# Two transformer layers with attention, pooling mixer and gated feed-forward

A Trainium2 kernel in raw Bass, and a series of changes to it. Each change is traced through the code, then its result is given.

The kernel streams weights in numbered chunks through a ring of `RING` = 4 slots: the sync program loads `raw`, a high part goes to `wh`, the remainder `raw` minus `wh` goes to `wl`, and the tensor engine forms three products per block into PSUM banks. Counting semaphores carry each chunk: `loaded[j]` for the load, `high_split` for `wh`, `low_split` for `wl`, and `used` when the matmuls have read the slot. The scalar engine writes most of `wh`, the vector engine writes it for the first six rounds of `in1`, and the gpsimd program writes `wl`. Around this stream the engines run two layers of input projections, attention, output projection, a gated feed-forward and norms, with further semaphores for every hand-over. The gate-up phases and the tensor engine's down phases use hardware loops whose trip index enters most of the awaited counts.

## The inputs

The reference program's inputs, by name, type and shape:

~~~text
x: float32 [1, 512, 1024]
norm_mix_pre: float32 [1, 1024]
w_in: float32 [1, 1024, 1536]
q_norm_a: float32 [1, 64]
k_norm_a: float32 [1, 64]
sink_b: float32 [1, 8]
group_norm_a: float32 [1, 512]
group_norm_b: float32 [1, 512]
w_out: float32 [1, 1024, 1024]
norm_mix_post: float32 [1, 1024]
norm_ffn_pre: float32 [1, 1024]
w_gate: float32 [1, 1024, 2816]
w_up: float32 [1, 1024, 2816]
w_down: float32 [1, 2816, 1024]
norm_ffn_post: float32 [1, 1024]
norm1_g_2: float32 [1, 1024]
w_in_2: float32 [1, 1024, 2056]
b_forget_2: float32 [1, 8]
w_pool_2: float32 [1, 4, 128, 128]
pool_scale_2: float32 [1, 512]
w_out_2: float32 [1, 1024, 1024]
norm2_g_2: float32 [1, 1024]
w_gate_2: float32 [1, 1024, 2816]
w_up_2: float32 [1, 1024, 2816]
w_down_2: float32 [1, 2816, 1024]
final_g_2: float32 [1024]
~~~

## The kernel

This version passes the check below. Parts that the changes do not touch are left out, as marked.

~~~python
from contextlib import ExitStack
import numpy as np
import concourse.bass as bass
from concourse import mybir
F32 = mybir.dt.float32
F32R = mybir.dt.float32r
BF16 = mybir.dt.bfloat16
ACT = mybir.ActivationFunctionType
ALU = mybir.AluOpType
P = 128
S = 512
D = 1024
KT = D // P
HD = 64
HALF = HD // 2
QB = S // P
FF = 2816
FT = FF // P
EPS = 1e-6
SCALE = HD ** -0.5
ROPE_THETA = 10000.0
WINDOWS = (2, 4, 8, 16)
MASKED = -1e30
RING = 4
CH = 8
IN1_VECTOR = 6
SPLIT = 5
PR = 4
PT = 3
TURN = 7
VALUES = 9
VECTOR_LAST, GPSIMD_LAST = (0, 1, 2, 3, 4), (5, 6, 7)
DOWN = (8, 8, 6)
# ... lines 34 to 37 left out
PHASES = [("in1", len(IN1), 1), ("out1", KT, 1), ("gu1", 2 * FT, 1), ("down1", KT, len(DOWN)),
# ... lines 39 to 45 left out
CHUNKS = _c
COLS = {}
# ... lines 48 to 53 left out
NCOLS = _o
NMATS = 5
def key_range(kind, q):
    return {"full": (0, QB), "causal": (0, q + 1), "window": (max(q - 1, 0), min(q + 2, QB))}[kind]
def query_range(kind, kb):
    qs = [q for q in range(QB) if key_range(kind, q)[0] <= kb < key_range(kind, q)[1]]
    return qs[0], qs[-1] + 1
# ... lines 61 to 64 left out
def build(nc, x_in, w_in, wpool_in, cols_in, mats_in, rope_in, out):
    ctx = ExitStack()
    with ctx:
        def sem(name):
            return ctx.enter_context(nc.semaphore(name))
        base = (nc.sbuf_base + 31) // 32 * 32
        KB = 1024
        top = [base]
        def place(name, shape, dt=F32, at=None):
            n = 4 if dt != BF16 else 2
            for d in shape[1:]:
                n *= d
            if at is None:
                at = top[0]
                top[0] += (n + 31) // 32 * 32
            return nc.alloc_sbuf_tensor_at(name, list(shape), dt, offset=at)
# ... lines 81 to 141 left out
        banks = [ctx.enter_context(nc.psum_tensor(f"bank{i}", [P, S], F32)) for i in range(8)]
        def col(name, i=0, rows=slice(0, P)):
            return cols[rows, COLS[name] + i:COLS[name] + i + 1]
# ... lines 145 to 160 left out
        def link(eng, name, ins):
            links[name] += 1
            ins.then_inc({"v": v_link, "a": a_link}[name], 1)
            eng.wait_ge({"v": v_link, "a": a_link}[name], links[name])
        class Norm:
            def __init__(self, name):
                self.squared = sem(name + "_squared")
                self.added = sem(name + "_added")
                self.summed = sem(name + "_summed")
                self.ready = sem(name + "_ready")
        class Split:
            def __init__(self, name):
                self.high = sem(name + "_high")
                self.low = sem(name + "_low")
# ... lines 175 to 181 left out
        x_final_g = sem("x_final_gpsimd")
        def over_chunks(eng, lo, hi, step):
            a, b = -(-lo // RING) * RING, hi // RING * RING
            if b - a < 2 * RING:
                a = b = hi
            for c in range(lo, a):
                step(0, c, c % RING)
            if b > a:
                with eng.Fori(0, (b - a) // RING) as i:
                    for j in range(RING):
                        step(i, a + j, j)
            for c in range(b, hi):
                step(0, c, c % RING)
        def act_split(act, c, i=0, per=RING):
            if c >= CHUNKS:
                return
            j = c % RING
            act.wait_ge(loaded[j], (16 * per // RING) * i + 16 * (c // RING + 1))
            if c >= RING:
                act.wait_ge(used, per * i + (c + 1 - RING))
            act.activation(wh[:, j, :, :], raw[:, j, :, :], ACT.Copy).then_inc(high_split, 1)
        def slot_wait(eng, c):
            eng.wait_ge(low_split, c + 1)
        class InPhase:
            def __init__(self, name, tiles, norm, h, kh, kl, vh, vl):
                self.name, self.tiles, self.norm, self.h = name, tiles, norm, h
                self.kh, self.kl, self.vh, self.vl = kh, kl, vh, vl
                self.c0, self.t0 = CHUNK0[name], TILE0[name]
                self.swapped = sem(name + "_swapped")
                self.sq_ready = sem(name + "_head_squares")
                self.aux = sem(name + "_aux")
                self.rh_ready = sem(name + "_head_ln")
                self.rh_exped = sem(name + "_head_rms")
                self.worked = sem(name + "_worked")
                self.fin = Split(name + "_split")
                self.mix = Split(name + "_pool_split")
                self.log = sem(name + "_log")
                self.rotated = sem(name + "_rotated")
                self.scaled = sem(name + "_scaled")
                n = len(tiles)
                self.roped = [m for m in range(n) if "rope" in tiles[m][0]]
                self.normed = [m for m in range(n) if tiles[m][0] == "norm_rope"]
                self.exp_slot = self.normed[-1] + 2 if self.normed else None
                self.lag = {m: 1 if tiles[m][0] == "plain" else
                            self.exp_slot + 1 + self.normed.index(m) - m if tiles[m][0] == "norm_rope" else 2
                            for m in range(n)}
                self.fins = [m for s in range(n + 3) for m in range(n) if m + self.lag[m] == s]
# ... lines 229 to 245 left out
            def aux_index(self, what):
                return self.aux_order.index(what)
            def aux_bank(self, what):
                return banks[4 + self.aux_index(what) % 2]
            def fin_count(self, m):
                return self.fins.index(m) + 1
# ... lines 252 to 264 left out
        def products(pe, bank, slot, blocks, ah, al, k0, first, last):
            for n, b in enumerate(blocks):
                k = k0 + n
                pe.matmul(bank[:, :], wh[:, slot, b, :], ah[:, k, :], start=first and n == 0, stop=False)
                pe.matmul(bank[:, :], wh[:, slot, b, :], al[:, k, :], start=False, stop=False)
                ins = pe.matmul(bank[:, :], wl[:, slot, b, :], ah[:, k, :], start=False,
                                stop=last and n == len(blocks) - 1)
            return ins
        def bank_free(pe, t, i=0):
            if t >= 4:
                pe.wait_ge(bank_read, 4 * i + (t - 3))
# ... lines 276 to 293 left out
        EARLY = [(k, j) for k in range(SPLIT) for j in range(4)] + [(k, 0) for k in range(SPLIT, KT)]
        START = [(k, j) for a, b in ((0, 4), (4, 6), (6, 8)) for j in range(2) for k in range(a, b)]
        def rest_of_first_group(pe, c0, t0, j):
            products(pe, banks[(t0 + j) % 4], (c0 + j) % RING, range(SPLIT, KT), hh, hl, SPLIT, False, True)\
                .then_inc(used, 1)
        def sum_squares(pe, norm, n_added, source, bank, last=None):
            pe.wait_ge(norm.added, n_added)
            ins = pe.matmul(bank[:, :], ones[:, :], source[:, :], start=True, stop=last is None)
            if last is not None:
                pe.wait_ge(norm.squared, n_added + 1)
                ins = pe.matmul(bank[:, :], ones[:, :], last, start=False, stop=True)
            ins.then_inc(norm.summed, 1)
        def pe_in(pe, ph):
            n = len(ph.tiles)
            for m in range(n + 4):
# ... lines 309 to 319 left out
                for what in ph.aux_at[m]:
                    kind, tile = what
                    a = ph.aux_index(what)
                    if a >= 2:
# ... lines 324 to 326 left out
                        elif k2 == "norm_rope":
                            pe.wait_ge(ph.rh_ready, ph.normed.index(t2) + 1)
                        elif k2 == "v":
                            pe.wait_ge(ph.fin.low, ph.fin_count(t2))
# ... lines 331 to 337 left out
                    elif kind == "norm_rope":
                        pe.wait_ge(ph.sq_ready, ph.normed.index(tile) + 1)
                        pe.matmul(bank[:, :], headmean[:, :], squares[ph.normed.index(tile) % 2][:, :], start=True, stop=True).then_inc(ph.aux, 1)
                    elif kind == "v":
                        pe.wait_ge(bank_read, ph.t0 + tile + 1)
# ... lines 343 to 353 left out
        def aux_count(ph, what):
            return len([w for w in ph.aux_order[:ph.aux_index(what) + 1] if w[0] != "sumsq"])
        def vec_in(v, ph):
            n = len(ph.tiles)
            finished = 0
            for m in range(n + 5):
                if finished:
                    v.wait_ge(ph.fin.low, finished)
                if m < n:
# ... lines 363 to 365 left out
                    rows = slice(0, 8) if kind == "forget" else slice(0, P)
                    v.wait_ge(used, ph.c0 + m + 1)
                    if m == 0:
                        v.wait_ge(ph.norm.ready, 1)
                    if m >= 2 and ph.tiles[m - 2][0] == "v":
                        v.wait_ge(ph.aux, aux_count(ph, ("v", m - 2)))
                    if m >= 2 and ph.tiles[m - 2][0] == "norm_rope":
                        v.wait_ge(ph.sq_ready, ph.normed.index(m - 2) + 1)
                    v.tensor_tensor(ta[rows, m % 2, :], banks[(ph.t0 + m) % 4][rows, :], rstd[rows, :], ALU.mult)\
                        .then_inc(bank_read, 1)
                    if ph is in1 and m < IN1_VECTOR:
                        c = ph.c0 + m + RING
                        v.wait_ge(high_split, c)
                        v.wait_ge(loaded[c % RING], 16 * (c // RING + 1))
                        v.tensor_copy(wh[:, c % RING, :, :], raw[:, c % RING, :, :]).then_inc(high_split, 1)
                if 0 <= m - 1 < n:
                    vec_work(v, ph, m - 1)
                for f in range(n):
                    if f + ph.lag[f] == m:
                        vec_finish(v, ph, f)
                        finished += 1
                if 0 <= m - 4 < n and ph.tiles[m - 4][0] == "pool":
                    g = ph.tiles[m - 4][2]
                    v.wait_ge(ph.mix.high, g + 1)
                    v.scalar_tensor_tensor(ml[:, 4 + g, :], ph.aux_bank(("pool", m - 4))[:, :], col("pool_scale", g),
                                           mh[:, 4 + g, :].bitcast(F32), ALU.mult, ALU.subtract).then_inc(ph.mix.low, 1)
        def vec_work(v, ph, m):
            kind, what, i = ph.tiles[m]
            r = m % 2
            if kind in ("rope", "norm_rope"):
                v.wait_ge(bank_read, ph.t0 + m + 1)
                if ph.roped.index(m) == 0:
                    v.wait_ge(rope_loaded, 16)
                table = 0 if kind == "norm_rope" else 2
                if kind == "norm_rope":
                    ins = v.scalar_tensor_tensor(tb[:, r, :], ta[:, r, :], col("k_norm" if what == "k" else "q_norm"),
                                                 rope[:, table, :], ALU.mult, ALU.mult)
                else:
                    ins = v.tensor_tensor(tb[:, r, :], ta[:, r, :], rope[:, table, :], ALU.mult)
                v.wait_ge(ph.swapped, 4 * (ph.roped.index(m) + 1))
                link(v, "v", ins)
                link(v, "v", v.tensor_tensor(sw[:, r, :], sw[:, r, :], rope[:, table + 1, :], ALU.mult))
                if kind == "rope":
                    v.tensor_tensor(tb[:, r, :], tb[:, r, :], sw[:, r, :], ALU.add).then_inc(ph.worked, 1)
                else:
                    idx = ph.normed.index(m)
                    v.tensor_tensor(nrope[:, idx, :], tb[:, r, :], sw[:, r, :], ALU.add).then_inc(ph.rotated, 1)
                    v.wait_ge(ph.rotated, idx + 1)
            elif kind == "pool":
                if ph.pools.index(m):
                    v.wait_ge(ph.worked, ph.worked_order_count(ph.pools[ph.pools.index(m) - 1]))
                v.wait_ge(bank_read, ph.t0 + m + 1)
                w = WINDOWS[i]
                src, step = ta[:, r, :], 1
                dst = [tb, sw]
                turn = 0
                while step < w:
                    o = dst[turn][:, r, :]
                    v.tensor_copy(o[:, 0:step], src[:, 0:step]).then_inc(v_link, 1)
                    links["v"] += 1
                    link(v, "v", v.tensor_tensor(o[:, step:S], src[:, step:S], src[:, 0:S - step], ALU.add))
                    src, step, turn = o, 2 * step, 1 - turn
                v.tensor_tensor(acc[:, 0:w], src[:, 0:w], cols[:, COLS["inv_count"]:COLS["inv_count"] + w], ALU.mult)\
                    .then_inc(v_link, 1)
                links["v"] += 1
                link(v, "v", v.scalar_tensor_tensor(tb[:, r, w:S], src[:, w:S], 1.0 / w, ta[:, r, w:S], ALU.mult, ALU.subtract))
                v.tensor_tensor(tb[:, r, 0:w], acc[:, 0:w], ta[:, r, 0:w], ALU.subtract).then_inc(ph.worked, 1)
            elif kind == "forget":
                v.wait_ge(bank_read, ph.t0 + m + 1)
                z, l, c = ta[0:8, r, :], sw[0:8, r, :], tb[0:8, r, :]
                link(v, "v", v.tensor_scalar(z, z, col("b_forget", 0, slice(0, 8)), None, ALU.add))
                v.scalar_tensor_tensor(l, z, -1.0, z, ALU.mult, ALU.max).then_inc(ph.log, 1)
                v.wait_ge(ph.log, 3)
                link(v, "v", v.tensor_scalar(z, z, 0.0, None, ALU.min))
                link(v, "v", v.tensor_tensor_scan(c, z, l, 0.0, ALU.add, ALU.subtract))
                v.tensor_scalar(c, c, -1.0 / SCALE, None, ALU.mult).then_inc(ph.worked, 1)
        def vec_finish(v, ph, m):
            kind, what, i = ph.tiles[m]
            r = m % 2
            high, low = ph.dest(m)
            if kind == "norm_rope":
                idx = ph.normed.index(m)
            v.wait_ge(ph.fin.high, ph.fin_count(m))
            if kind == "forget":
                v.wait_ge(cs_zeroed, 1)
            if kind == "plain":
                for a, b in ((0, HD), (HD, P)):
                    own, other = slice(a, b), slice(HD - a, P - a)
                    if what == "q":
                        dst, high = ((mh, ml)[a > 0][other, i, :], (mh, ml)[a > 0][own, i, :])
                    else:
                        dst, high = kl2[own, i, :], (k0, k1)[a > 0][own, i, :]
                    ins = v.tensor_tensor(dst, ta[own, r, :], high.bitcast(F32), ALU.subtract)
                    if a == 0:
                        ins.then_inc(ph.half, 1)
                        v.wait_ge(ph.half, ph.plains.index(m) + 1)
                ins.then_inc(ph.fin.low, 1)
                return
            if kind == "v":
                src = ph.aux_bank(("v", m))[:, :]
            elif kind == "plain":
                src = ta[:, r, :]
            elif kind == "forget":
                src = tb[0:8, r, :]
            elif kind == "norm_rope":
                src = nrope[:, idx, :]
            else:
                src = tb[:, r, :]
            v.tensor_tensor(low, src, high.bitcast(F32), ALU.subtract).then_inc(ph.fin.low, 1)
        def act_in(act, ph):
            n = len(ph.tiles)
            for m in range(n + 5):
                if m == 0:
                    act_rstd(act, ph.norm, ph.aux_bank(("sumsq", -1)), rstd, D)
                if m < n:
# ... lines 481 to 489 left out
                    if kind == "norm_rope":
                        idx = ph.normed.index(m)
                        if idx >= 2:
                            act.wait_ge(ph.aux, aux_count(ph, ("norm_rope", ph.normed[idx - 2])))
                        act.activation(squares[idx % 2][:, :], ta[:, r, :], ACT.Square).then_inc(ph.sq_ready, 1)
                if m - 1 >= 0 and m - 1 < n and ph.tiles[m - 1][0] == "forget":
                    l = sw[0:8, (m - 1) % 2, :]
# ... lines 497 to 505 left out
                if m == ph.exp_slot:
                    act.wait_ge(ph.rh_ready, len(ph.normed))
                    for idx in range(len(ph.normed)):
                        act.activation(nrms[:, idx, :], nrms[:, idx, :], ACT.Exp, scale=-0.5).then_inc(ph.rh_exped, 1)
                for f in range(n):
                    if f + ph.lag[f] == m:
                        act_finish(act, ph, f)
                if m < n and (ph is in2 or m >= IN1_VECTOR):
                    if ph is in1 and m == IN1_VECTOR:
                        act.wait_ge(high_split, ph.c0 + m + RING)
                    act_split(act, ph.c0 + m + RING)
                if 0 <= m - 4 < n and ph.tiles[m - 4][0] == "pool":
# ... lines 518 to 521 left out
        def act_finish(act, ph, m):
# ... lines 523 to 538 left out
            elif kind == "norm_rope":
                act.wait_ge(ph.scaled, ph.normed.index(m) + 1)
                src = nrope[:, ph.normed.index(m), :]
            else:
# ... lines 543 to 547 left out
        def worked_order_count(ph, m):
            return ph.worked_order.index(m) + 1
        InPhase.worked_order_count = worked_order_count
        def act_rstd(act, norm, bank, dst, count):
            act.wait_ge(norm.summed, 1)
            link(act, "a", act.activation(dst[:, :], bank[:, :], ACT.Ln, bias=col("eps"), scale=1.0 / count))
            act.activation(dst[:, :], dst[:, :], ACT.Exp, scale=-0.5).then_inc(norm.ready, 1)
# ... lines 555 to 570 left out
        def tile_of(ph, what, i):
            return next(m for m in range(len(ph.tiles)) if ph.tiles[m][1:] == (what, i))
        def pe_attention(pe, at, extra):
            ph = at.ph
            for n in range(at.n + VALUES):
                if n < at.n:
                    pe_scores(pe, at, n)
                if TURN <= n < at.n + TURN:
                    pe_turn(pe, at, n - TURN)
                if n >= VALUES:
                    pe_values(pe, at, n - VALUES)
                for f in extra.get(n, ()):
                    f()
        def pe_scores(pe, at, n):
# ... lines 585 to 587 left out
            if n == 0:
                pe.wait_ge(bank_read, ph.t0 + len(ph.tiles))
            if j == 0:
                m = max(ph.fin_count(tile_of(ph, "q", qt)), ph.fin_count(tile_of(ph, "k", kt)))
# ... lines 592 to 614 left out
        def pe_turn(pe, at, n):
            kind = at.heads[n // 4][0]
            kb, s = n % 4, n // 4
            q0, q1 = query_range(kind, kb)
            pe.wait_ge(at.normed, 4 * s + q1)
            if n == 0 or n == 1:
                pe.wait_ge(at.ph.fin.low, len(at.ph.tiles))
                if at.ph.pools:
                    pe.wait_ge(at.ph.mix.low, len(at.ph.pools))
            if n >= 2:
                pe.wait_ge(at.pt.low, n - 1)
# ... lines 626 to 644 left out
        def vec_attention(v, at, extra):
            for n in range(at.n + VALUES + 1):
                if n < at.n:
# ... lines 648 to 655 left out
                    v.tensor_scalar(pr[:, s % PR, j, lo * P:hi * P], banks[n % 4][:, lo * P:hi * P], -SCALE, init,
                                    ALU.mult, ALU.min, accum_out=negm[:, c]).then_inc(at.maxed, 1)
                if TURN <= n < at.n + TURN:
                    k = n - TURN
                    q0, q1 = query_range(at.heads[k // 4][0], k % 4)
                    v.wait_ge(at.pt.high, k + 1)
                    v.tensor_tensor(ptl[:, k % PT, q0 * P:q1 * P], banks[4 + k % 2][:, q0 * P:q1 * P],
                                    pth[:, k % PT, q0 * P:q1 * P].bitcast(F32), ALU.subtract).then_inc(at.pt.low, 1)
                if 1 <= n <= at.n:
                    k = n - 1
# ... lines 666 to 684 left out
        def act_attention(act, at, extra):
            for n in range(at.n + VALUES + 1):
# ... lines 687 to 694 left out
                if n < at.n:
# ... lines 696 to 699 left out
                    act.wait_ge(at.maxed, n + 1)
                    p = pr[:, s % PR, j, lo * P:hi * P]
                    act.activation(p, p, ACT.Exp, bias=negm[:, c], scale=-1.0, accum_out=rsum[:, c]).then_inc(at.exped, 1)
                    if kind == "window" and j == QB - 1:
# ... lines 704 to 714 left out
        def pool_attention(g, at):
            for n in range(at.n):
                kind = at.heads[n // 4][0]
                lo, hi = key_range(kind, n % 4)
                p = pr[:, (n // 4) % PR, n % 4, lo * P:hi * P]
                g.wait_ge(at.inverted, n + 1)
                g.tensor_scalar(p, p, rden[:, n % 8:n % 8 + 1], 1.0, ALU.mult, ALU.mult).then_inc(at.normed, 1)
        def act_square(act, norm, k, src, ring=sw):
            if k >= 2:
                act.wait_ge(norm.added, k - 1)
            act.activation(ring[:, k % 2, :], src, ACT.Square).then_inc(norm.squared, 1)
        def add_square(eng, norm, k, dst, ring=sw):
            eng.wait_ge(norm.squared, k + 1)
            if k == 0:
                eng.tensor_copy(dst[:, :], ring[:, 0, :]).then_inc(norm.added, 1)
            else:
                eng.wait_ge(norm.added, k)
                eng.tensor_tensor(dst[:, :], dst[:, :], ring[:, k % 2, :], ALU.add).then_inc(norm.added, 1)
        def vec_take(v, name, per, norm, mixed):
            c0, t0 = CHUNK0[name], TILE0[name]
            for d in range(KT):
                v.wait_ge(norm.squared, d + 1)
                v.tensor_copy(mixed[:, d, :], banks[(t0 + d) % 4][:, :]).then_inc(bank_read, 1)
                if d < KT - 1:
                    add_square(v, norm, d, acc)
        def act_take(act, name, per, norm, mixed):
            for d in range(KT):
                for p in range(per):
                    if (name, d, p) != ("down1", 0, 0):
                        act_split(act, CHUNK0[name] + per * d + p + RING)
                act.wait_ge(used, CHUNK0[name] + per * (d + 1))
                act_square(act, norm, d, banks[(TILE0[name] + d) % 4][:, :])
        def vec_post(v, norm, mixed, post, x_new, h, pre):
            v.wait_ge(norm.ready, 1)
            for k in range(KT + 1):
                if k < KT:
                    link(v, "v", v.scalar_tensor_tensor(ta[:, k % 2, :], mixed[:, k, :], col(post, k), rstd[:, :],
                                                        ALU.mult, ALU.mult))
                    v.tensor_tensor(xres[:, k, :], xres[:, k, :], ta[:, k % 2, :], ALU.add).then_inc(x_new, 1)
                if k >= 1:
                    vec_h_low(v, k - 1, h, pre)
        def vec_h_low(v, k, h, pre):
            v.wait_ge(h.high, k + 1)
            v.scalar_tensor_tensor(hl[:, k, :], xres[:, k, :], col(pre, k), hh[:, k, :].bitcast(F32),
                                   ALU.mult, ALU.subtract).then_inc(h.low, 1)
        def act_h(act, k, x_new, h, pre, norm, before=0):
            act.wait_ge(x_new, before + k + 1)
            act.activation(hh[:, k, :], xres[:, k, :], ACT.Copy, scale=col(pre, k)).then_inc(h.high, 1)
            act_square(act, norm, k, xres[:, k, :])
        class GateUp:
            def __init__(self, name):
                self.c0, self.t0 = CHUNK0[name], TILE0[name]
                self.silu = sem(name + "_silu")
                self.product = sem(name + "_product")
                self.up = sem(name + "_up")
                self.hidden = Split(name + "_hidden")
        gu1, gu2 = GateUp("gu1"), GateUp("gu2")
        def pe_gate_up(pe, gu, h, norm):
            def group(i):
                for j in range(4):
                    slot = (gu.c0 + j) % RING
                    pe.wait_ge(low_split, 4 * i + gu.c0 + j + 1)
                    bank_free(pe, gu.t0 + j, i)
                    products(pe, banks[(gu.t0 + j) % 4], slot, range(KT), hh, hl, 0, True, True).then_inc(used, 1)
            first_group(pe, gu.c0, gu.t0, h, EARLY)
            rest_of_first_group(pe, gu.c0, gu.t0, 1)
            sum_squares(pe, norm, KT, acc, banks[5])
            for j in (2, 3):
                rest_of_first_group(pe, gu.c0, gu.t0, j)
            with pe.Fori(1, FT // 2) as i:
                group(i)
        def vec_gate_up(v, gu, norm):
            v.wait_ge(norm.ready, 1)
            with v.Fori(0, FT // 2) as i:
                for r in range(2):
                    f = 2 * i + r
                    v.wait_ge(used, gu.c0 + 4 * i + 2 * r + 1)
                    v.tensor_tensor(ta[:, r, :], banks[(gu.t0 + 2 * r) % 4][:, :], rstd[:, :], ALU.mult).then_inc(bank_read, 1)
                    v.wait_ge(used, gu.c0 + 4 * i + 2 * r + 2)
                    v.tensor_tensor(sw[:, r, :], banks[(gu.t0 + 2 * r + 1) % 4][:, :], rstd[:, :], ALU.mult)\
                        .then_inc(bank_read, 1)
                    v.wait_ge(gu.silu, f + 1)
                    v.wait_ge(bank_read, gu.t0 + 4 * i + 2 * r + 2)
                    v.tensor_tensor(tb[:, r, :], tb[:, r, :], sw[:, r, :], ALU.mult).then_inc(gu.product, 1)
                    v.wait_ge(gu.hidden.high, f + 1)
                    v.tensor_tensor(gl[:, f, :], tb[:, r, :], gh[:, f, :].bitcast(F32), ALU.subtract)\
                        .then_inc(gu.hidden.low, 1)
        def act_gate_up(act, gu):
            with act.Fori(0, FT // 2) as i:
                for r in range(2):
                    f = 2 * i + r
                    act.wait_ge(bank_read, gu.t0 + 4 * i + 2 * r + 1)
                    act.activation(tb[:, r, :], ta[:, r, :], ACT.Silu).then_inc(gu.silu, 1)
                    act.wait_ge(gu.product, f + 1)
                    act_split(act, gu.c0 + RING + 2 * r + 1, i)
                    act.activation(gh[:, f, :], tb[:, r, :], ACT.Copy).then_inc(gu.hidden.high, 1)
                    act_split(act, gu.c0 + RING + 2 * r + 2, i)
        def pe_down(pe, name, gu):
            c0, t0 = CHUNK0[name], TILE0[name]
            per = len(DOWN)
            with pe.Fori(0, KT // 4) as i:
                for d in range(4):
                    bank_free(pe, t0 + d, i)
                    k0 = 0
                    for p in range(per):
                        cj = per * d + p
                        slot = (c0 + cj) % RING
                        pe.wait_ge(low_split, c0 + 4 * per * i + cj + 1)
                        pe.wait_ge(gu.hidden.low, k0 + DOWN[p])
                        products(pe, banks[(t0 + d) % 4], slot, range(DOWN[p]), gh, gl, k0, p == 0, p == per - 1)\
                            .then_inc(used, 1)
                        k0 += DOWN[p]
        def pe_out_tile(pe, name, k, first, ready):
            c0, t0 = CHUNK0[name], TILE0[name]
            ready()
            for j in range(4):
                if first:
                    slot_wait(pe, c0 + j)
                    bank_free(pe, t0 + j)
                products(pe, banks[(t0 + j) % 4], (c0 + j) % RING, [k], mh, ml, k, first, False)
        def pe_out(pe, name, order, ready, done=0, between=None):
            c0, t0 = CHUNK0[name], TILE0[name]
            for n in range(done, 6):
                if n == 2 and between:
# ... lines 839 to 850 left out
        def taken_by(kind, i):
            position = max(h for h in range(len(HEADS1)) if HEADS1[h][0] == kind and HEADS1[h][1] % 4 == i)
            return 4 * position + QB + VALUES, position + 1
        def act_group(act, ready_sem, count, norm, k, src, ring):
            act.wait_ge(ready_sem, count)
            act_square(act, norm, k, src[:, k, :], ring)
        def vec_group_scale(v, norm, g, i, src, r):
            k = 4 * g + i
            if i == 0:
                v.wait_ge(norm.ready, 1)
            if i >= 2:
                v.wait_ge(mixsplit1.low, k - 1)
            v.scalar_tensor_tensor(ta[:, i % 2, :], src[:, i, :], col("group", k), r[:, :], ALU.mult, ALU.mult)\
                .then_inc(group_scaled, 1)
        def vec_group_low(v, g, i):
            k = 4 * g + i
            v.wait_ge(mixsplit1.high, k + 1)
            v.tensor_tensor(ml[:, k, :], ta[:, i % 2, :], mh[:, k, :].bitcast(F32), ALU.subtract).then_inc(mixsplit1.low, 1)
        def act_group_norm(act, g, i):
            k = 4 * g + i
            act.wait_ge(group_scaled, k + 1)
            act.activation(mh[:, k, :], ta[:, i % 2, :], ACT.Copy).then_inc(mixsplit1.high, 1)
# ... lines 873 to 875 left out
        SUM_A = at1.n
        block = ctx.enter_context(nc.Block())
        @block.sync
        def _(sp):
            sp.dma_start(cols[:, :], cols_in).then_inc(cols_loaded, 16)
            for i in range(4):
                sp.dma_start(raw[:, i, :, :], w_in[i]).then_inc(loaded[i], 16)
                sp.dma_start(xres[:, 2 * i:2 * i + 2, :], x_in[:, 2 * i:2 * i + 2, :]).then_inc(x_loaded[i], 16)
            sp.dma_start(ones[:, :], mats_in[1]).then_inc(mats_loaded, 16)
            sp.dma_start(ident[:, :], mats_in[0]).then_inc(mats_loaded, 16)
            sp.dma_start(headmean[:, :], mats_in[2]).then_inc(mats_loaded, 16)
            sp.dma_start(mats_raw[:, :, :], mats_in[3:5].rearrange("m p n -> p m n")).then_inc(masks_loaded, 16)
            sp.dma_start(rope[:, :, :], rope_in).then_inc(rope_loaded, 16)
            def load(i, c, j):
                sp.wait_ge(low_split, RING * i + c + 1 - RING)
                src = w_in[c] if isinstance(i, int) else w_in[bass.ds(RING * i + c, 1), :, :, :].rearrange("o p k n -> (o p) k n")
                sp.dma_start(raw[:, j, :, :], src).then_inc(loaded[j], 16)
            over_chunks(sp, RING, CHUNKS, load)
            for k in (0, 1, 5, 2, 3, 6, 4, 7):
                if k in VECTOR_LAST:
                    sp.wait_ge(x_final, VECTOR_LAST.index(k) + 1)
                else:
                    sp.wait_ge(x_final_g, GPSIMD_LAST.index(k) + 1)
                sp.dma_start(out[:, k, :], final[:, k, :]).then_inc(out_stored, 16)
            sp.wait_ge(out_stored, 16 * KT)
        @block.gpsimd
        def _(g):
            def split(i, c, j):
                g.wait_ge(high_split, RING * i + c + 1)
                g.tensor_tensor(wl[:, j, :, :], raw[:, j, :, :], wh[:, j, :, :].bitcast(F32), ALU.subtract)\
                    .then_inc(low_split, 1)
            def split_until(lo, name):
                over_chunks(g, lo, CHUNK0[name] + RING, split)
                return CHUNK0[name] + RING
            for c in range(RING + len(IN1)):
                step = c - RING - in1.exp_slot
                for idx in range(max(0, 2 * step - 1), min(2 * step + 1, len(in1.normed))):
                    g.wait_ge(in1.rotated, idx + 1)
                    g.wait_ge(in1.rh_exped, idx + 1)
                    g.tensor_tensor(nrope[:, idx, :], nrope[:, idx, :], nrms[:, idx, :], ALU.mult).then_inc(in1.scaled, 1)
                split(0, c, c % RING)
            c = RING + len(IN1)
            pool_attention(g, at1)
            c = split_until(c, "gu1")
            for k in range(KT):
                add_square(g, n_fp, k, acc)
            c = split_until(c, "in2")
            for k in range(KT):
                add_square(g, n_in2, k, acc)
            c = split_until(c, "out2")
            pool_attention(g, at2)
            over_chunks(g, c, CHUNKS, split)
            g.wait_ge(n_fin.ready, 1)
            for k in GPSIMD_LAST:
                g.wait_ge(x_gained, k + 1)
                g.tensor_tensor(final[:, k, :], final[:, k, :], rstd[:, :], ALU.mult).then_inc(x_final_g, 1)
        @block.scalar
        def _(act):
            act.wait_ge(cols_loaded, 16)
            for k in range(KT):
                if k % 2 == 0:
                    act_split(act, k // 2)
                act.wait_ge(x_loaded[k // 2], 16)
                act.activation(hh[:, k, :], xres[:, k, :], ACT.Copy, scale=col("mix_pre", k)).then_inc(h_in1.high, 1)
                act_square(act, n_x, k, xres[:, k, :])
            act.wait_ge(mats_loaded, 48)
            act.wait_ge(masks_loaded, 16)
# ... lines 943 to 966 left out
            for k in range(KT):
                act_h(act, k, x_new1, h_ffn1, "ffn_pre", n_fp)
            act_split(act, CHUNK0["gu1"] + RING)
            act_rstd(act, n_fp, banks[5], rstd, D)
            act_gate_up(act, gu1)
            act_take(act, "down1", len(DOWN), n_fo, mixed2)
            act_rstd(act, n_fo, banks[4], rstd, D)
            act.wait_ge(used, CHUNK0["in2"])
            act.dma_start(wp[:, :, :], wpool_in).then_inc(wpool_loaded, 16)
            for k in range(KT):
# ... lines 977 to 981 left out
            for k in range(KT):
                act_split(act, CHUNK0["out2"] + k + RING)
                act_h(act, k, bank_read, h_ffn2, "norm2", n_f2, TILE0["out2"])
            act_split(act, CHUNK0["gu2"] + RING)
            act_rstd(act, n_f2, banks[5], rstd, D)
            act_gate_up(act, gu2)
            for k in range(KT):
                for p in range(len(DOWN)):
                    if (k, p) != (0, 0):
                        act_split(act, CHUNK0["down2"] + len(DOWN) * k + p + RING)
                act.wait_ge(bank_read, TILE0["down2"] + k + 1)
                act_square(act, n_fin, k, xres[:, k, :])
                act.activation(final[:, k, :], xres[:, k, :], ACT.Copy, scale=col("final", k)).then_inc(x_gained, 1)
            act_rstd(act, n_fin, banks[4], rstd, D)
        @block.vector
        def _(v):
            for k in range(KT):
                vec_h_low(v, k, h_in1, "mix_pre")
                if k >= 1:
                    add_square(v, n_x, k - 1, acc)
            add_square(v, n_x, KT - 1, acc)
            vec_in(v, in1)
            extra = {}
            for i in range(4):
                for kind, norm, dst, ring in (("full", n_ga, acc, sw), ("window", n_gb, rstd, tb)):
                    if (kind, i) != ("window", 3):
                        extra.setdefault(taken_by(kind, i)[0], []).append(
                            lambda i=i, norm=norm, dst=dst, ring=ring: add_square(v, norm, i, dst, ring))
            for i in range(4):
                extra.setdefault(SUM_A + 5 + i, []).append(lambda i=i: vec_group_scale(v, n_ga, 0, i, oa, rh))
                extra[SUM_A + 5 + i].append(lambda i=i: vec_group_low(v, 0, i))
            vec_attention(v, at1, extra)
            add_square(v, n_gb, 3, rstd, tb)
            for i in range(5):
                if i < 4:
                    vec_group_scale(v, n_gb, 1, i, ob, acc)
                if i >= 1:
                    vec_group_low(v, 1, i - 1)
            vec_take(v, "out1", 1, n_mp, mixed1)
            vec_post(v, n_mp, mixed1, "mix_post", x_new1, h_ffn1, "ffn_pre")
            vec_gate_up(v, gu1, n_fp)
            vec_take(v, "down1", len(DOWN), n_fo, mixed2)
            vec_post(v, n_fo, mixed2, "ffn_post", x_new2, h_in2, "norm1")
            v.memset(cs[:, :].bitcast(F32), 0.0).then_inc(cs_zeroed, 1)
            v.wait_ge(wpool_split.high, 1)
            v.tensor_tensor(wpl[:, :, :], wp[:, :, :], wph[:, :, :].bitcast(F32), ALU.subtract).then_inc(wpool_split.low, 1)
            vec_in(v, in2)
            vec_attention(v, at2, {})
            for k in range(KT):
                v.wait_ge(used, CHUNK0["out2"] + k + 1)
                v.tensor_tensor(xres[:, k, :], banks[(TILE0["out2"] + k) % 4][:, :], xres[:, k, :], ALU.add).then_inc(bank_read, 1)
                v.wait_ge(bank_read, TILE0["out2"] + k + 1)
                vec_h_low(v, k, h_ffn2, "norm2")
                add_square(v, n_f2, k, acc)
            vec_gate_up(v, gu2, n_f2)
            for k in range(KT):
                v.wait_ge(used, CHUNK0["down2"] + len(DOWN) * (k + 1))
                v.tensor_tensor(xres[:, k, :], banks[(TILE0["down2"] + k) % 4][:, :], xres[:, k, :], ALU.add).then_inc(bank_read, 1)
                if k < KT - 1:
                    add_square(v, n_fin, k, acc)
            v.wait_ge(n_fin.ready, 1)
            for k in VECTOR_LAST:
                v.wait_ge(x_gained, k + 1)
                v.tensor_tensor(final[:, k, :], final[:, k, :], rstd[:, :], ALU.mult).then_inc(x_final, 1)
        @block.tensor
        def _(pe):
            pe_in(pe, in1)
            pe.wait_ge(consts_ready, 5)
            def sum_a():
                pe.wait_ge(at1.maxed, at1.n)
                sum_squares(pe, n_ga, 4, acc, banks[0])
            extra = {SUM_A: [sum_a]}
            extra[at1.n + 8] = [lambda: pe_out_tile(pe, "out1", 0, True, lambda: pe.wait_ge(mixsplit1.low, 1))]
            pe_attention(pe, at1, extra)
            pe.wait_ge(at1.pt.low, at1.n)
            pe_out(pe, "out1", list(range(8)), lambda k: pe.wait_ge(mixsplit1.low, k + 1),
                   1, lambda: sum_squares(pe, n_gb, 4, rstd, banks[5]))
            sum_squares(pe, n_mp, KT - 1, acc, banks[4], sw[:, (KT - 1) % 2, :])
            pe_gate_up(pe, gu1, h_ffn1, n_fp)
            pe_down(pe, "down1", gu1)
            sum_squares(pe, n_fo, KT - 1, acc, banks[4], sw[:, (KT - 1) % 2, :])
            pe_in(pe, in2)
            pe_attention(pe, at2, {})
            pe_out(pe, "out2", [4, 5, 6, 7, 0, 1, 2, 3], lambda k: k < 4 and pe.wait_ge(at2.o.low, 2 * k + 2))
            pe_gate_up(pe, gu2, h_ffn2, n_f2)
            pe_down(pe, "down2", gu2)
            sum_squares(pe, n_fin, KT - 1, acc, banks[4], sw[:, (KT - 1) % 2, :])
def _tiles(w, columns=None):
    if columns is not None:
        w = w[:, columns]
    k, n = w.shape
    return w.reshape(k // P, P, n // P, P).transpose(2, 1, 0, 3)
def _pairs(i):
    return list(range(i * HD, i * HD + HD)) + list(range((i + 4) * HD, (i + 4) * HD + HD))
def _per_feature(v):
    return v.reshape(-1, P).T
def kernel(**inputs):
# ... lines 1079 to 1093 left out
    def gate_up(gate, up):
        return _np.stack([_tiles(gate), _tiles(up)], axis=1).reshape(2 * FT, P, CH, P)
    def down(w):
        t = _np.zeros((KT, P, len(DOWN) * CH, P), f)
        t[:, :, 0:FT, :] = w.reshape(FT, P, KT, P).transpose(2, 1, 0, 3)
        return t.reshape(KT, P, len(DOWN), CH, P).transpose(0, 2, 1, 3, 4).reshape(KT * len(DOWN), P, CH, P)
# ... lines 1100 to 1103 left out
    def put(name, v):
        cols[:v.shape[0], COLS[name]:COLS[name] + v.shape[1]] = v
    put("mix_pre", _per_feature(a["norm_mix_pre"][0]))
    put("q_norm", _np.tile(a["q_norm_a"][0], 2)[:, None])
    put("k_norm", _np.tile(a["k_norm_a"][0], 2)[:, None])
# ... lines 1109 to 1139 left out
    args = [nc.dram_tensor(n, v.shape, mybir.dt.from_np(v.dtype), kind="ExternalInput").ap() for n, v in arrays.items()]
    out = nc.dram_tensor("out_t", (P, KT, S), F32, kind="ExternalOutput").ap()
# ... lines 1142 to 1146 left out
~~~

## The check

Each version is built for the chip and then run in the instruction-level simulator with its race detector on. The run must end, and the outputs must be finite and agree with the reference within bounds. A version can fail by a data race (a PSUM bank conflict among them), a semaphore race, a deadlock, NaN or inf, wrong values, a read of memory that it has not written, or a refusal by the build. The simulator fills memory that was never written with NaN and refuses most reads of bytes that still belong to an earlier tile.

## Change 1, to the kernel above

This one passes the check and is taken as given; later changes start from it.

~~~diff
--- before.py
+++ after.py
@@ -200,6 +200,13 @@
             if c >= RING:
                 act.wait_ge(used, per * i + (c + 1 - RING))
             act.activation(wh[:, j, :, :], raw[:, j, :, :], ACT.Copy).then_inc(high_split, 1)
+        def vec_split(v, c, i=0):
+            if c >= CHUNKS:
+                return
+            j = c % RING
+            v.wait_ge(high_split, RING * i + c + 1)
+            v.tensor_tensor(wl[:, j, :, :], raw[:, j, :, :], wh[:, j, :, :].bitcast(F32), ALU.subtract)\
+                .then_inc(low_split, 1)
         def slot_wait(eng, c):
             eng.wait_ge(low_split, c + 1)
         class InPhase:
~~~

## Change 2, on top of change 1

~~~diff
--- before.py
+++ after.py
@@ -385,6 +385,7 @@
                         v.wait_ge(high_split, c)
                         v.wait_ge(loaded[c % RING], 16 * (c // RING + 1))
                         v.tensor_copy(wh[:, c % RING, :, :], raw[:, c % RING, :, :]).then_inc(high_split, 1)
+                    vec_split(v, ph.c0 + m + RING)
                 if 0 <= m - 1 < n:
                     vec_work(v, ph, m - 1)
                 for f in range(n):
@@ -740,6 +741,9 @@
         def vec_take(v, name, per, norm, mixed):
             c0, t0 = CHUNK0[name], TILE0[name]
             for d in range(KT):
+                for p in range(per):
+                    if (name, d, p) != ("down1", 0, 0):
+                        vec_split(v, c0 + per * d + p + RING)
                 v.wait_ge(norm.squared, d + 1)
                 v.tensor_copy(mixed[:, d, :], banks[(t0 + d) % 4][:, :]).then_inc(bank_read, 1)
                 if d < KT - 1:
@@ -791,6 +795,7 @@
             with pe.Fori(1, FT // 2) as i:
                 group(i)
         def vec_gate_up(v, gu, norm):
+            vec_split(v, gu.c0 + RING)
             v.wait_ge(norm.ready, 1)
             with v.Fori(0, FT // 2) as i:
                 for r in range(2):
@@ -803,9 +808,11 @@
                     v.wait_ge(gu.silu, f + 1)
                     v.wait_ge(bank_read, gu.t0 + 4 * i + 2 * r + 2)
                     v.tensor_tensor(tb[:, r, :], tb[:, r, :], sw[:, r, :], ALU.mult).then_inc(gu.product, 1)
+                    vec_split(v, gu.c0 + RING + 2 * r + 1, i)
                     v.wait_ge(gu.hidden.high, f + 1)
                     v.tensor_tensor(gl[:, f, :], tb[:, r, :], gh[:, f, :].bitcast(F32), ALU.subtract)\
                         .then_inc(gu.hidden.low, 1)
+                    vec_split(v, gu.c0 + RING + 2 * r + 2, i)
         def act_gate_up(act, gu):
             with act.Fori(0, FT // 2) as i:
                 for r in range(2):
@@ -907,31 +914,16 @@
             sp.wait_ge(out_stored, 16 * KT)
         @block.gpsimd
         def _(g):
-            def split(i, c, j):
-                g.wait_ge(high_split, RING * i + c + 1)
-                g.tensor_tensor(wl[:, j, :, :], raw[:, j, :, :], wh[:, j, :, :].bitcast(F32), ALU.subtract)\
-                    .then_inc(low_split, 1)
-            def split_until(lo, name):
-                over_chunks(g, lo, CHUNK0[name] + RING, split)
-                return CHUNK0[name] + RING
-            for c in range(RING + len(IN1)):
-                step = c - RING - in1.exp_slot
-                for idx in range(max(0, 2 * step - 1), min(2 * step + 1, len(in1.normed))):
-                    g.wait_ge(in1.rotated, idx + 1)
-                    g.wait_ge(in1.rh_exped, idx + 1)
-                    g.tensor_tensor(nrope[:, idx, :], nrope[:, idx, :], nrms[:, idx, :], ALU.mult).then_inc(in1.scaled, 1)
-                split(0, c, c % RING)
-            c = RING + len(IN1)
+            for idx in range(len(in1.normed)):
+                g.wait_ge(in1.rotated, idx + 1)
+                g.wait_ge(in1.rh_exped, idx + 1)
+                g.tensor_tensor(nrope[:, idx, :], nrope[:, idx, :], nrms[:, idx, :], ALU.mult).then_inc(in1.scaled, 1)
             pool_attention(g, at1)
-            c = split_until(c, "gu1")
             for k in range(KT):
                 add_square(g, n_fp, k, acc)
-            c = split_until(c, "in2")
             for k in range(KT):
                 add_square(g, n_in2, k, acc)
-            c = split_until(c, "out2")
             pool_attention(g, at2)
-            over_chunks(g, c, CHUNKS, split)
             g.wait_ge(n_fin.ready, 1)
             for k in GPSIMD_LAST:
                 g.wait_ge(x_gained, k + 1)
@@ -1003,6 +995,8 @@
         @block.vector
         def _(v):
             for k in range(KT):
+                if k % 2 == 0:
+                    vec_split(v, k // 2)
                 vec_h_low(v, k, h_in1, "mix_pre")
                 if k >= 1:
                     add_square(v, n_x, k - 1, acc)
@@ -1037,11 +1031,15 @@
             for k in range(KT):
                 v.wait_ge(used, CHUNK0["out2"] + k + 1)
                 v.tensor_tensor(xres[:, k, :], banks[(TILE0["out2"] + k) % 4][:, :], xres[:, k, :], ALU.add).then_inc(bank_read, 1)
+                vec_split(v, CHUNK0["out2"] + k + RING)
                 v.wait_ge(bank_read, TILE0["out2"] + k + 1)
                 vec_h_low(v, k, h_ffn2, "norm2")
                 add_square(v, n_f2, k, acc)
             vec_gate_up(v, gu2, n_f2)
             for k in range(KT):
+                for p in range(len(DOWN)):
+                    if (k, p) != (0, 0):
+                        vec_split(v, CHUNK0["down2"] + len(DOWN) * k + p + RING)
                 v.wait_ge(used, CHUNK0["down2"] + len(DOWN) * (k + 1))
                 v.tensor_tensor(xres[:, k, :], banks[(TILE0["down2"] + k) % 4][:, :], xres[:, k, :], ALU.add).then_inc(bank_read, 1)
                 if k < KT - 1:
~~~

The change moves the subtraction that fills `wl` from the gpsimd program to calls of `vec_split` on the vector engine, placed in `vec_in` before `vec_work`. Two things are to be checked: whether the `high_split` count that each `vec_split` in `vec_in` awaits can be reached before `vec_work(v, ph, m - 1)` increments `log` or `worked`, and whether the calls in `vec_gate_up` and `vec_take` cover each later chunk once.

In round `m` of `vec_in`, `vec_split` gets `c` = `ph.c0 + m + RING` and waits for `high_split` to reach `c + 1`. In `in2` that increment is `act_split(act, ph.c0 + m + RING)`, late in round `m` of `act_in`. If tile `m - 1` is `"forget"`, `act_in` first handles `l = sw[0:8, (m - 1) % 2, :]`, which `vec_work(v, ph, m - 1)` writes with the first increment of `log`. Such a tile belongs to `in2`, since its `vec_finish` waits on `cs_zeroed`, raised between the two `vec_in` calls.

The circle closes there. The vector engine stands in `vec_split` with `high_split` at `c`, one short; the scalar engine needs that first increment of `log` and finds 0; the `vec_work` that raises it is queued behind `vec_split`. The Trainium skill, page "PSUM — Partial Sum Buffer", calls both queues strict FIFO.

In `vec_gate_up`, one call plus 11 trips of four cover `gu.c0 + 4` to `gu.c0 + 48`. `vec_take` for `down1` skips its first pair and continues from there, each chunk once. The second layer's feed-forward is never reached.

Verdict: it deadlocks.

Result: the version deadlocked.

~~~text
DeadlockException: Deadlock detected!
simulate(): machine quiescent with 28 timeline(s) still parked — deadlock:
  core 0 I-1350: parked on SemWait { wait: SyncWait { sync_type: semaphore, id: 196, ant_name: Some("in2_log"), wait_mode: sem_ge_imm, wait_value: Some(1), wait_reg: None }, receive_overhead_ns: 8 }
  core 0 I-1352: parked on DeviceAcquire { device: Engine { engine: Activation, component: WAIT_STAGE }, role: OTHER, parts: DeviceParts { mask: 65535, mode: 0 } }
  core 0 I-1354: parked on DeviceAcquire { device: Engine { engine: Activation, component: WAIT_STAGE }, role: OTHER, parts: DeviceParts { mask: 65535, mode: 0 } }
  core 0 I-1356: parked on DeviceAcquire { device: Engine { engine: Activation, component: WAIT_STAGE }, role: OTHER, parts: DeviceParts { mask: 65535, mode: 0 } }
[cut]
~~~

## Change 3, on top of change 1

~~~diff
--- before.py
+++ after.py
@@ -391,6 +391,8 @@
                     if f + ph.lag[f] == m:
                         vec_finish(v, ph, f)
                         finished += 1
+                if m < n:
+                    vec_split(v, ph.c0 + m + RING)
                 if 0 <= m - 4 < n and ph.tiles[m - 4][0] == "pool":
                     g = ph.tiles[m - 4][2]
                     v.wait_ge(ph.mix.high, g + 1)
@@ -740,6 +742,9 @@
         def vec_take(v, name, per, norm, mixed):
             c0, t0 = CHUNK0[name], TILE0[name]
             for d in range(KT):
+                for p in range(per):
+                    if (name, d, p) != ("down1", 0, 0):
+                        vec_split(v, c0 + per * d + p + RING)
                 v.wait_ge(norm.squared, d + 1)
                 v.tensor_copy(mixed[:, d, :], banks[(t0 + d) % 4][:, :]).then_inc(bank_read, 1)
                 if d < KT - 1:
~~~

The change calls `vec_split` from `vec_in`, after the `vec_finish` loop, and from `vec_take`, while the gpsimd program keeps its own `split` calls. Two things are to be checked: whether each value of `low_split` still tells `pe` and `load` that one particular chunk is ready, and whether every write of a `wl` slot is ordered against other writes and the matmuls that read it.

Round 0 of `vec_in` for `in1` copies chunk 4 into `wh`, bringing `high_split` to 5, and `vec_split(v, 4)` then increments `low_split`. The gpsimd loop still issues `split(0, 4, 0)` on that same count of 5, so chunk 4 is counted twice by two engines. In its first trip `load` waits for `RING * i + c + 1 - RING`, which is 3 for chunk 6 and means that chunk 2 has been split. The vector's wait on `loaded[0]` follows only SP's wait for 1; its wait for chunk 6's load comes in round 2. SP's wait for 3 may therefore be met by gpsimd's third increment or by the vector's: a semaphore race on `low_split`. A chip can be harmed too, since 4 plus two counts for chunk 4 gives the 6 that `slot_wait` asks for chunk 5, with chunk 1 still in `wl` slot 1.

Both engines also write `wl` slot 0 unordered. The Trainium skill, page "GPSIMD Engine Reference", gives GpSimd about twice the vector's time for two-input work, so the vector's increment is likely to come first.

Verdict: it fails with a semaphore race.

Result: the version failed with a semaphore race.

~~~text
SemaphoreRace: DVE (I-1996) increments semaphore 115:weights_low_split from 4 to 5 and is not ordered after SP (I-7331)'s wait for it >= 3, which can be met by Pool (I-194) (incremented it to 3) and also by this update: on hardware the wait may pass after either.
~~~

## Change 4, on top of change 1

~~~diff
--- before.py
+++ after.py
@@ -391,6 +391,8 @@
                     if f + ph.lag[f] == m:
                         vec_finish(v, ph, f)
                         finished += 1
+                if m < n:
+                    vec_split(v, ph.c0 + m + RING)
                 if 0 <= m - 4 < n and ph.tiles[m - 4][0] == "pool":
                     g = ph.tiles[m - 4][2]
                     v.wait_ge(ph.mix.high, g + 1)
@@ -740,6 +742,9 @@
         def vec_take(v, name, per, norm, mixed):
             c0, t0 = CHUNK0[name], TILE0[name]
             for d in range(KT):
+                for p in range(per):
+                    if (name, d, p) != ("down1", 0, 0):
+                        vec_split(v, c0 + per * d + p + RING)
                 v.wait_ge(norm.squared, d + 1)
                 v.tensor_copy(mixed[:, d, :], banks[(t0 + d) % 4][:, :]).then_inc(bank_read, 1)
                 if d < KT - 1:
@@ -791,6 +796,7 @@
             with pe.Fori(1, FT // 2) as i:
                 group(i)
         def vec_gate_up(v, gu, norm):
+            vec_split(v, gu.c0 + RING)
             v.wait_ge(norm.ready, 1)
             with v.Fori(0, FT // 2) as i:
                 for r in range(2):
@@ -803,9 +809,11 @@
                     v.wait_ge(gu.silu, f + 1)
                     v.wait_ge(bank_read, gu.t0 + 4 * i + 2 * r + 2)
                     v.tensor_tensor(tb[:, r, :], tb[:, r, :], sw[:, r, :], ALU.mult).then_inc(gu.product, 1)
+                    vec_split(v, gu.c0 + RING + 2 * r + 1, i)
                     v.wait_ge(gu.hidden.high, f + 1)
                     v.tensor_tensor(gl[:, f, :], tb[:, r, :], gh[:, f, :].bitcast(F32), ALU.subtract)\
                         .then_inc(gu.hidden.low, 1)
+                    vec_split(v, gu.c0 + RING + 2 * r + 2, i)
         def act_gate_up(act, gu):
             with act.Fori(0, FT // 2) as i:
                 for r in range(2):
@@ -907,31 +915,16 @@
             sp.wait_ge(out_stored, 16 * KT)
         @block.gpsimd
         def _(g):
-            def split(i, c, j):
-                g.wait_ge(high_split, RING * i + c + 1)
-                g.tensor_tensor(wl[:, j, :, :], raw[:, j, :, :], wh[:, j, :, :].bitcast(F32), ALU.subtract)\
-                    .then_inc(low_split, 1)
-            def split_until(lo, name):
-                over_chunks(g, lo, CHUNK0[name] + RING, split)
-                return CHUNK0[name] + RING
-            for c in range(RING + len(IN1)):
-                step = c - RING - in1.exp_slot
-                for idx in range(max(0, 2 * step - 1), min(2 * step + 1, len(in1.normed))):
-                    g.wait_ge(in1.rotated, idx + 1)
-                    g.wait_ge(in1.rh_exped, idx + 1)
-                    g.tensor_tensor(nrope[:, idx, :], nrope[:, idx, :], nrms[:, idx, :], ALU.mult).then_inc(in1.scaled, 1)
-                split(0, c, c % RING)
-            c = RING + len(IN1)
+            for idx in range(len(in1.normed)):
+                g.wait_ge(in1.rotated, idx + 1)
+                g.wait_ge(in1.rh_exped, idx + 1)
+                g.tensor_tensor(nrope[:, idx, :], nrope[:, idx, :], nrms[:, idx, :], ALU.mult).then_inc(in1.scaled, 1)
             pool_attention(g, at1)
-            c = split_until(c, "gu1")
             for k in range(KT):
                 add_square(g, n_fp, k, acc)
-            c = split_until(c, "in2")
             for k in range(KT):
                 add_square(g, n_in2, k, acc)
-            c = split_until(c, "out2")
             pool_attention(g, at2)
-            over_chunks(g, c, CHUNKS, split)
             g.wait_ge(n_fin.ready, 1)
             for k in GPSIMD_LAST:
                 g.wait_ge(x_gained, k + 1)
@@ -1003,6 +996,8 @@
         @block.vector
         def _(v):
             for k in range(KT):
+                if k % 2 == 0:
+                    vec_split(v, k // 2)
                 vec_h_low(v, k, h_in1, "mix_pre")
                 if k >= 1:
                     add_square(v, n_x, k - 1, acc)
@@ -1037,11 +1032,15 @@
             for k in range(KT):
                 v.wait_ge(used, CHUNK0["out2"] + k + 1)
                 v.tensor_tensor(xres[:, k, :], banks[(TILE0["out2"] + k) % 4][:, :], xres[:, k, :], ALU.add).then_inc(bank_read, 1)
+                vec_split(v, CHUNK0["out2"] + k + RING)
                 v.wait_ge(bank_read, TILE0["out2"] + k + 1)
                 vec_h_low(v, k, h_ffn2, "norm2")
                 add_square(v, n_f2, k, acc)
             vec_gate_up(v, gu2, n_f2)
             for k in range(KT):
+                for p in range(len(DOWN)):
+                    if (k, p) != (0, 0):
+                        vec_split(v, CHUNK0["down2"] + len(DOWN) * k + p + RING)
                 v.wait_ge(used, CHUNK0["down2"] + len(DOWN) * (k + 1))
                 v.tensor_tensor(xres[:, k, :], banks[(TILE0["down2"] + k) % 4][:, :], xres[:, k, :], ALU.add).then_inc(bank_read, 1)
                 if k < KT - 1:
~~~

The change moves the subtraction that fills `wl` from the gpsimd program to calls of `vec_split` on the vector engine, placed in `vec_in` after the `vec_finish` loop. Two things are to be checked: whether each `high_split` count awaited in `vec_in` can be reached without a later vector instruction, such as one incrementing `log`, and whether the calls across all phases raise `low_split` once per chunk, in order.

In round `m` of `vec_in`, `vec_split(v, ph.c0 + m + RING)` stands below `vec_work(v, ph, m - 1)`. For `in1` rounds 0 to 5 the vector's own `tensor_copy` makes the awaited increment. Otherwise it is `act_split` in round `m` of `act_in`, whose `used` count is `ph.c0 + m + 1`, already awaited at the top of the vector's round. The scalar block for a forget tile concerns `m - 1`, and `v.wait_ge(ph.log, 3)` sits above the call. For `scaled`, the last `rotated` comes in round `normed[-1] + 1`, before `exp_slot`. Every `lag` is at least 1, so for a tile that `act_finish` takes in round `m` the `vec_work` also stands above the call. The awaited count needs no later vector instruction.

The prelude covers chunks 0 to 3, `vec_in` the next `len(IN1)`, and `out1` eight more, to `gu1.c0 + 3`. `vec_gate_up` adds one and 11 trips of four, ending on the `down1` chunk that `vec_take` skips; 23 calls then reach `in2`'s fourth chunk. `in2`, `out2`, `gu2` and `down2` continue likewise until `c >= CHUNKS` returns. One FIFO engine raises `low_split`, so `c + 1` means chunk `c`; each slot's `used` count precedes `high_split`, so matmuls finish before `wl` is rewritten.

Verdict: it passes the check.

Result: the version passed the check.
